# A change to a kernel

A Trainium2 kernel in raw Bass. Each change is traced through the code before it is run; then its result is given, and at the end why.

## The inputs

From the reference program:

~~~python
D_MODEL = 1024
BATCH = 1
SEQ = 256
DEPTH = 2
GRID_W = 64
CTX_LEN = 256
EPS = 1e-6
A_HEADS = 4
A_HEAD_DIM = 128
A_WIDTH = A_HEADS * A_HEAD_DIM
SHORT_CONV_W = 5
DELTA_CHUNK = 64
B_Q_HEADS = 8
B_KV_HEADS = 2
B_HEAD_DIM = 64
B_GROUP = B_Q_HEADS // B_KV_HEADS
B_WIDTH = B_Q_HEADS * B_HEAD_DIM
B_KV_WIDTH = B_KV_HEADS * B_HEAD_DIM
ROPE_AXIS_PAIRS = B_HEAD_DIM // 4
ROPE_THETA = 10000.0
Q_BLOCK = 128
OFF_Z_A = 3 * A_WIDTH
OFF_BA_A = OFF_Z_A + A_WIDTH
OFF_Q_B = OFF_BA_A + 4 * A_HEADS
OFF_K_B = OFF_Q_B + B_WIDTH
OFF_V_B = OFF_K_B + B_KV_WIDTH
HYB_IN_WIDTH = OFF_V_B + B_KV_WIDTH
MIX_WIDTH = A_WIDTH + B_WIDTH
CONF_WIDTH = D_MODEL
CONF_KERNEL = 31
FFN_HIDDEN = ((8 * D_MODEL + 3 * 256 - 1) // (3 * 256)) * 256
N_EVEN = (DEPTH + 1) // 2
N_ODD = DEPTH // 2
F32 = jnp.float32
DEPTH_2 = 4
N_MIXERS = 3
ALPHA = (2.0 * DEPTH_2) ** 0.25
BETA = (8.0 * DEPTH_2) ** -0.25
LN_EPS = 1e-5
HEAD_NORM_EPS = 1e-6
HGRN_EXPAND = 128
HGRN_DK = HGRN_EXPAND
def setup_inputs(seed=0):
    out = dict(first_inputs(seed))
    for name, value in second_inputs(seed + 1).items():
        if name != "x":
            out[name + "_2"] = value
    return out
def setup_inputs(seed=0):
    import zlib
    import numpy as np
    out = dict(_drawn_inputs(seed))
    spreads = {}
    factors = {'g_ffn_post': 2.836,
     'hyb_out_norm': 3.832,
     'hyb_q_norm': 8.0,
     'hyb_k_norm': 8.0,
     'conf_b_in': 8.0,
     'conf_dw_b': 5.493,
     'conf_ln_g': 3.162,
     'conf_ln_b': 8.0,
     'conf_b_out': 5.935,
     'hgrn_norm_w_2': 8.0,
     'hgrn_lb_logits_2': 6.299,
     'mlstm_norm_w_2': 8.0,
     's5_a_re_2': 64.0,
     's5_a_im_2': 63.272,
     's5_log_dt_2': 64.0,
     's5_b_re_2': 64.0,
     's5_b_im_2': 64.0,
     's5_c_re_2': 64.0,
     's5_c_im_2': 64.0}
    for name, (base, spread) in spreads.items():
        noise = np.random.default_rng([zlib.crc32(name.encode()), seed]).standard_normal(out[name].shape)
        drawn = base * np.exp(spread * noise) if base else spread * noise
        out[name] = __import__('jax').numpy.asarray(drawn.astype(out[name].dtype))
    for name, factor in factors.items():
        out[name] = (out[name] * factor).astype(out[name].dtype)
    return out
~~~

## The kernel

This version passes the check below. Parts that the changes do not touch are left out, as marked.

~~~python
from contextlib import ExitStack
import numpy as np
import concourse.bass as bass
from concourse import mybir
F32 = mybir.dt.float32
F32R = mybir.dt.float32r
U32 = mybir.dt.uint32
ALU = mybir.AluOpType
ACT = mybir.ActivationFunctionType
AXX = mybir.AxisListType.X
P = 128
D = 1024
KC = D // P
T = 256
TT = T // P
FFN = 2816
FC = FFN // P
COND = 6 * D // P
# ... lines 19 to 31 left out
CONV_C = 31
PAD_C = CONV_C // 2
# ... lines 34 to 68 left out
def columns_of(table):
    at, out = 0, {}
# ... lines 71 to 74 left out
VEC_AT, VEC_N = columns_of(VECTORS)
CONST_AT, CONST_N = columns_of(CONSTANTS)
class Signal:
    def __init__(self, sem):
        self.sem, self.count = sem, 0
    def events(self, n):
        first = self.count + 1
        self.count += n
        return [(self.sem, first + i) for i in range(n)]
    def event(self):
        return self.events(1)[0]
class Chain:
    def __init__(self, eng, sem):
        self.eng, self.sem, self.count = eng, sem, 0
    def link(self, ins):
        self.count += 1
        ins.then_inc(self.sem, 1)
        self.eng.wait_ge(self.sem, self.count)
    def step(self, ins, behind):
        self.count += 1
        ins.then_inc(self.sem, 1)
        if self.count > behind:
            self.eng.wait_ge(self.sem, self.count - behind)
class Job:
    def __init__(self, ap, before, full, free):
        self.ap, self.before, self.full, self.free = ap, before, full, free
class Weights:
# ... lines 102 to 104 left out
        self.at, self.release = 0, False
        self.split_slabs = []
        self.count = 0
# ... lines 108 to 114 left out
    def next(self, pe):
        i = self.at
        self.release = i > 0
        self.at += 1
        if i in self.split_slabs:
            s = self.split_slabs.index(i)
            pe.wait_ge(self.split_done, s + 1)
            return self.parts[:, s % SPLITS, 0, :], self.parts[:, s % SPLITS, 1, :]
        pe.wait_ge(self.loaded[i % RING], 16 * (i // RING + 1))
        return self.ring[:, i % RING, :],
# ... lines 125 to 140 left out
    def split_through(self, dve, last):
        while self.split_to < len(self.split_slabs) and self.split_slabs[self.split_to] <= last:
            s = self.split_to
            i = self.split_slabs[s]
            for half in range(2):
                cols = slice(half * SLAB // 2, (half + 1) * SLAB // 2)
                dve.wait_ge(self.rounded, 2 * s + half + 1)
# ... lines 148 to 151 left out
    def matmul(self, pe, *args, **kw):
        mm = pe.matmul(*args, **kw)
        if self.release:
            mm.then_inc(self.used, 1)
            self.release = False
        return mm
# ... lines 158 to 162 left out
class Core:
    def __init__(self, nc, ctx, vec_dram, const_dram):
# ... lines 165 to 167 left out
        def sem(name):
# ... lines 169 to 180 left out
        with nc.sbuf_tensor("work", [P, self.work_n], F32) as work:
# ... lines 182 to 189 left out
        self.loaded = [sem(f"slab_loaded{i}") for i in range(RING)]
        self.used = sem("slab_used")
        self.consts_loaded = sem("consts_loaded")
        self.act_chain = sem("act_chain")
        self.dve_chain = sem("dve_chain")
        self.pool_chain = sem("pool_chain")
        self.bank_full = [Signal(sem(f"bank{i}_full")) for i in range(BANKS)]
        self.bank_free = [Signal(sem(f"bank{i}_free")) for i in range(BANKS)]
        self.last_free = [None] * BANKS
        self.jobs = 0
        self.counters = {}
        self.sem = sem
        self.weights = Weights(self.ring, weight_parts, self.loaded, self.used, sem("slab_rounded"),
                               sem("slab_split"))
# ... lines 204 to 206 left out
    def counter(self, name):
        if name not in self.counters:
            self.counters[name] = Signal(self.sem(name))
        return self.counters[name]
    def job(self, free=None):
        b = self.jobs % BANKS
        self.jobs += 1
        job = Job(self.psum[:, b, :], self.last_free[b], self.bank_full[b].event(),
                  free or self.bank_free[b].event())
        self.last_free[b] = job.free
        return job
    def take(self, n):
        return [self.job() for _ in range(n)]
    def v(self, name, i=0, n=1, rows=P):
        at = VEC_AT[name][0] + i
        return self.vec[0:rows, at:at + n]
    def c(self, name, i=0, n=None, rows=P):
        at, size = CONST_AT[name]
        n = size if n is None else n
        return self.const[0:rows, at + i:at + i + n]
    def area(self, at, *shape):
        n = 1
        for s in shape:
            n *= s
        assert at + n <= self.work_n, (at, shape)
        flat = self.work[:, at:at + n]
        if len(shape) == 1:
            return flat
        if len(shape) == 2:
            return flat.rearrange("p (a b) -> p a b", b=shape[1])
        return flat.rearrange("p (a b c) -> p a b c", b=shape[1], c=shape[2])
def over_chunks(ap, n):
    return ap.unsqueeze(1).broadcast_to([ap.shape[0], n, ap.shape[1]])
def begin(eng, job):
    if job.before:
        eng.wait_ge(*job.before)
# ... lines 243 to 254 left out
    def gpsimd(self, pool):
        pass
# ... lines 257 to 278 left out
    def gpsimd(self, pool):
        pool.wait_ge(self.k.consts_loaded, 64)
def mod_columns(k, layer, first, n):
    at = 256 + (layer * COND + first) * 2
# ... lines 283 to 285 left out
        mm = k.weights.matmul(pe, out, k.silu_c[:, c, :], slab[:, c, :], start=(c == 0), stop=(c == KC - 1))
# ... lines 287 to 300 left out
class Modulation(Stage):
# ... lines 302 to 307 left out
        self.jobs = [k.job(e) for e in self.taken]
# ... lines 309 to 312 left out
        self.ready = k.counter("modulation_ready").event()
        k.mod_bank_free = self.biased
    def tensor(self, pe):
# ... lines 316 to 322 left out
        for j, job in enumerate(self.jobs):
            begin(pe, job)
            for half in range(2):
                slab = k.weights.next(pe)[0].rearrange("p (k c) -> p k c", k=KC)
# ... lines 327 to 332 left out
        for j, job in enumerate(self.jobs):
# ... lines 334 to 346 left out
class BackgroundModulation:
    def __init__(self, core):
        self.k = core
        self.work = [(0, n) for n in range(MOD_FIRST, COND // 2)] + [(1, n) for n in range(COND // 2)]
        self.full = core.counter("background_row").events(len(self.work))
# ... lines 352 to 354 left out
        self.ready = core.counter("modulation_ready").event()
        self.bank_free = core.mod_bank_free
        self.at = self.act_at = 0
        core.background = self
# ... lines 359 to 364 left out
    def fill(self, pe, pieces, last=None):
        k = self.k
        last = len(self.work) if last is None else last
        while pieces and self.at < 2 * last:
            i, half = divmod(self.at, 2)
# ... lines 370 to 400 left out
def root_inverse(act, chain, out, sums, eps, free=None):
    ins = act.activation(out, sums, ACT.Ln, bias=eps)
# ... lines 403 to 407 left out
    return act.activation(out, out, ACT.Exp, scale=-0.5)
# ... lines 409 to 412 left out
def split_normed(k, dve, out, parts, x, gain, shift, hi_ready, ready, out_ready=None):
# ... lines 414 to 423 left out
class PreNorm(Stage):
    def __init__(self, core, x, x_ready, out, gain, shift, split=False, sq_at=AT_SQ):
        self.x, self.x_ready, self.out, self.gain, self.shift = x, x_ready, out, gain, shift
# ... lines 427 to 433 left out
        self.job = k.job()
# ... lines 435 to 440 left out
        self.ready = k.counter("normed_ready").events(KC)
        self.root_free, k.root_free = k.root_free, self.ready[-1]
    def scalar(self, act):
        for c in range(KC):
            act.wait_ge(*self.x_ready[c])
# ... lines 446 to 477 left out
class OutProjection(Stage):
    def __init__(self, core, x, x_ready, chunks, rms_gain=None, bias=None, ln=None, glu=False, split=False):
        self.x, self.x_ready, self.chunks = x if isinstance(x, tuple) else (x,), x_ready, chunks
# ... lines 481 to 488 left out
        self.gate = k.area(AT_RS, 2, T)
# ... lines 490 to 518 left out
    def columns(self, pe, job, n, tiles):
        k = self.k
        out = job.ap[:, tiles * T:(tiles + 1) * T]
        for c in range(self.chunks):
# ... lines 523 to 531 left out
            if n == 0:
                pe.wait_ge(*self.x_ready[c])
# ... lines 534 to 536 left out
        for j, job in enumerate(self.out_jobs):
# ... lines 538 to 554 left out
    def scalar(self, act):
# ... lines 556 to 578 left out
        if self.glu:
            for c, job in enumerate(self.out_jobs):
# ... lines 581 to 584 left out
                act.activation(self.gate[:, c % 2, :], job.ap[:, T:2 * T], ACT.Sigmoid)\
                   .then_inc(self.gated[c][0], 1)
# ... lines 587 to 597 left out
    def vector(self, dve):
# ... lines 599 to 615 left out
        if self.glu:
            for c, job in enumerate(self.out_jobs):
                k.weights.split_through(dve, self.last_slab[c] + 1)
                dve.wait_ge(*self.gated[c])
# ... lines 620 to 648 left out
class GateUp(Stage):
    def __init__(self, core, x, x_ready):
        self.x, self.x_ready = x, x_ready
# ... lines 652 to 660 left out
        self.ready = k.counter("hidden_ready").events(FC)
        self.jobs = [k.job(free) for free in self.whole]
    def tensor(self, pe):
        k = self.k
        for j, job in enumerate(self.jobs):
            begin(pe, job)
            slab = [s.rearrange("p (k c) -> p k c", k=KC) for s in k.weights.next(pe)]
            for half in range(2):
                for c in range(KC):
                    if j == 0:
                        pe.wait_ge(*self.x_ready[c])
# ... lines 672 to 676 left out
        for j, job in enumerate(self.jobs):
# ... lines 678 to 683 left out
        for j, job in enumerate(self.jobs):
# ... lines 685 to 724 left out
class HybridProjection(Stage):
# ... lines 726 to 746 left out
        self.jobs = [k.job(free) for free in self.taken]
# ... lines 748 to 750 left out
        self.conv_ready = k.counter("conv_ready").events(12)
# ... lines 752 to 768 left out
    def tensor(self, pe):
# ... lines 770 to 775 left out
        for job, name in zip(self.gate_jobs, ("hyb_beta_w", "hyb_g_w")):
# ... lines 777 to 781 left out
        for n, (job, (_, tokens, _)) in enumerate(zip(self.jobs, self.chunks)):
            begin(pe, job)
            if n % 2 == 0:
                slab = k.weights.next(pe)[0].rearrange("p (k c) -> p k c", k=KC)
# ... lines 786 to 803 left out
    def scalar(self, act):
# ... lines 805 to 814 left out
        act.activation(self.g, g_job.ap[0:8, 0:T2], ACT.Identity, bias=dt_bias).then_inc(g_job.free[0], 1)
        act.wait_ge(*g_job.free)
        act.activation(k.cols[0:8, 0, 0:1], k.v("hyb_a_log", rows=8), ACT.Exp).then_inc(self.gate_linear[0], 1)
        k.act.link(act.activation(self.g_abs, self.g_abs, ACT.Exp, scale=-1.0))
        act.activation(self.g_abs, self.g_abs, ACT.Ln, bias=k.eps[0:8, 2:3]).then_inc(self.gate_exp[0], 1)
        act.wait_ge(*self.pad_clear)
        def silu(n):
            act.wait_ge(*self.convolved[n])
            x = self.chunks[n][0]
            act.activation(x, x, ACT.Silu).then_inc(self.conv_ready[n][0], 1)
        for n, (job, (x, tokens, kind)) in enumerate(zip(self.jobs, self.chunks)):
# ... lines 826 to 838 left out
        for i, (x, _, scale) in enumerate(self.heads):
            n = x.shape[1]
            if i < 8:
                act.wait_ge(*self.conv_ready[i])
# ... lines 843 to 848 left out
            act.activation(self.rs[i], self.sum_jobs[i].ap[:, 0:n], ACT.Ln, bias=k.eps[:, 0:1],
                           scale=scale).then_inc(self.log_ready[i][0], 1)
            for b, (members, roots) in enumerate(self.batches):
                if i == members[-1]:
                    act.wait_ge(*self.log_ready[i])
                    act.activation(roots, roots, ACT.Exp, scale=-0.5).then_inc(self.root_exp[b][0], 1)
# ... lines 855 to 900 left out
class HybridAttention(Stage):
# ... lines 902 to 926 left out
    def tensor(self, pe):
# ... lines 928 to 934 left out
        for u in range(len(self.units) + 1):
            if u < len(self.units):
                j, half, t = self.units[u]
# ... lines 938 to 984 left out
    def vector(self, dve):
        k = self.k
        for u in range(len(self.units) + 1):
# ... lines 988 to 996 left out
            if u >= 2 and u % 2 == 0:
                m = u // 2 - 1
                j, half, _ = self.units[u - 1]
# ... lines 1000 to 1003 left out
class DeltaColumns(Stage):
# ... lines 1005 to 1007 left out
        self.job = k.job(self.turned)
# ... lines 1009 to 1011 left out
        self.ready = k.counter("delta_columns").event()
    def tensor(self, pe):
# ... lines 1014 to 1016 left out
        for n in range(4):
            for i, x in enumerate((k.hyb.beta, k.hyb.g)):
                mm = pe.transpose(self.job.ap[:, i * 32 + n * 8:i * 32 + n * 8 + 8], x[:, n * P:(n + 1) * P],
                                  k.c("ident", 0, 8, rows=8))
# ... lines 1021 to 1023 left out
        for n in range(4):
            for d, tri in enumerate(("upto", "from_")):
                at = n * 8 + d * 4
                mm = pe.matmul(self.sum_job.ap[:, at:at + 4], k.c(tri), k.cols[:, C_G, at:at + 4],
# ... lines 1028 to 1045 left out
class Delta(Stage):
# ... lines 1047 to 1049 left out
    def setup(self):
        k = self.k
        s = self.seq
        self.gb, self.l, self.x, self.xt, self.qs = (
            k.area(at, 4, A_HEADS, P) for at in (H_GB, H_L, H_X, H_XT, H_QS))
# ... lines 1055 to 1071 left out
        self.x_ready = k.counter("inverse_x").events(4 * len(LEVELS))
        self.xt_ready = k.counter("inverse_xt").events(4 * len(LEVELS))
        self.level_jobs = {}
        for l in range(len(LEVELS)):
            for g in range(4):
                self.level_jobs[l, g, "q"] = k.job(self.q_ready[4 * l + g])
            for g in range(4):
                self.level_jobs[l, g, "x"] = k.job(self.x_ready[4 * l + g])
# ... lines 1080 to 1084 left out
        for g in range(4):
            self.w_jobs.append(k.job(self.w_ready[g]))
            self.u_jobs.append(k.job(self.u_ready[g]))
# ... lines 1088 to 1101 left out
        for i, (step, _, _) in enumerate(self.steps):
            zero = s == 0 and step == 0
            last = s == 1 and step == 1
            self.ws_jobs.append(None if zero else k.job(self.v_new[i]))
            self.kv_jobs.append(None if last else k.job(self.s_new[i]))
        if s == 1:
            self.out_jobs = k.take(TT)
    def tensor(self, pe):
        k, s = self.k, self.seq
        if s == 0:
            pe.wait_ge(*k.hyb.conv_ready[11])
            pe.wait_ge(*k.hyb.normed[7])
        for i, (job, src) in enumerate(zip(self.tok_jobs, (self.kf, self.kf, self.vf, self.vf))):
            begin(pe, job)
            at = s * T + (i % 2) * P
            for h in range(A_HEADS):
                mm = pe.transpose(job.ap[:, h * P:(h + 1) * P], src[:, h, at:at + P], k.c("ident"))
            mm.then_inc(job.full[0], 1)
        for g, (d, t) in enumerate(self.groups):
            begin(pe, self.gb_jobs[g])
            for h in range(A_HEADS):
                col = k.cols[:, C_G, (s * TT + t) * 8 + d * 4 + h:(s * TT + t) * 8 + d * 4 + h + 1]
                mm = pe.matmul(self.gb_jobs[g].ap[:, h * P:(h + 1) * P], col.broadcast_to([P, P]),
# ... lines 1125 to 1132 left out
        for l in range(len(LEVELS)):
# ... lines 1134 to 1145 left out
            for g in range(4):
                pe.wait_ge(*self.q_ready[4 * l + g])
                if l > 0:
                    pe.wait_ge(*self.x_ready[4 * (l - 1) + g])
# ... lines 1150 to 1176 left out
        for i, (step, d, t) in enumerate(self.steps):
            g = d * TT + t
            if self.ws_jobs[i] is not None:
# ... lines 1180 to 1183 left out
                for h in range(A_HEADS):
                    mm = pe.matmul(self.ws_jobs[i].ap[:, h * P:(h + 1) * P], self.qs[:, g, h, :],
                                   self.state[:, self.state_of(step), d * 4 + h, :], start=True, stop=True)
# ... lines 1187 to 1195 left out
        if s == 1:
            pe.wait_ge(*self.v_new[3])
            for t in range(TT):
                begin(pe, self.out_jobs[t])
                for h in range(A_HEADS):
                    out = self.out_jobs[t].ap[:, h * P:(h + 1) * P]
                    for d in range(DIRS):
                        g, step = d * TT + t, (t if d == 0 else 1 - t)
# ... lines 1204 to 1206 left out
                        pe.matmul(out, self.state[:, step, d * 4 + h, :], self.gb[:, g, h, :],
# ... lines 1208 to 1210 left out
    def state_of(self, step):
        return step if self.seq == 1 else 0
    def scalar(self, act):
# ... lines 1214 to 1216 left out
        for i, job in enumerate(self.tok_jobs):
            act.wait_ge(*job.full)
            dst = (self.kt, self.vt)[i // 2][:, i % 2, :, :]
            act.activation(dst, banked(job), ACT.Identity).then_inc(self.tok_ready[i][0], 1)
        for g in range(4):
            act.wait_ge(*self.gb_jobs[g].full)
            act.activation(self.gb[:, g, :, :], banked(self.gb_jobs[g]), ACT.Identity)\
               .then_inc(self.gb_ready[g][0], 1)
        for g in range(4):
            act.wait_ge(*self.diff[g])
            act.activation(self.l[:, g, :, :], self.l[:, g, :, :], ACT.Exp, scale=-1.0).then_inc(self.decay[g][0], 1)
        for l in range(len(LEVELS)):
            for g in range(4):
# ... lines 1230 to 1234 left out
                act.activation(self.qs[:, g, :, :], banked(job), ACT.Identity).then_inc(self.q_ready[n][0], 1)
                if g % 2:
                    k.background.take(act, 1)
        for g in range(4):
            act.wait_ge(*self.w_jobs[g].full)
            act.wait_ge(*self.level_jobs[len(LEVELS) - 1, g, "xt"].full)
            act.activation(self.qs[:, g, :, :], banked(self.w_jobs[g]), ACT.Copy, scale=-1.0)\
               .then_inc(self.w_ready[g][0], 1)
            act.wait_ge(*self.u_jobs[g].full)
            act.activation(self.x[:, g, :, :], banked(self.u_jobs[g]), ACT.Identity).then_inc(self.u_ready[g][0], 1)
# ... lines 1245 to 1252 left out
    def vector(self, dve):
# ... lines 1254 to 1256 left out
        def col(row, g, h):
            d, t = self.groups[g]
            at = (s * TT + t) * 8 + d * 4 + h
            return k.cols[:, row, at:at + 1]
        def four(mask):
            return mask.unsqueeze(1).broadcast_to([P, A_HEADS, P])
# ... lines 1263 to 1268 left out
        for g in range(4):
# ... lines 1270 to 1275 left out
            for x in (self.x, self.xt):
                ins = dve.tensor_copy(x[:, g, :, :], four(k.c("ident")))
# ... lines 1278 to 1289 left out
        for l in range(len(LEVELS)):
            mask(l, 2)
            mask(l, 3)
            for g in range(4):
                for which, x, ready in (("x", self.x, self.x_ready), ("xt", self.xt, self.xt_ready)):
# ... lines 1295 to 1310 left out
        for g, (d, t) in enumerate(self.groups):
            last = (P - 1) * (1 - d)
            at = (s * TT + t) * 8 + d * 4
            dve.tensor_tensor(k.cols[:, C_TAIL, g * 4:g * 4 + 4], self.gb[:, g, :, last],
                              k.cols[:, C_GC, at:at + 4], ALU.subtract)
# ... lines 1316 to 1341 left out
        for i, (step, d, t) in enumerate(self.steps):
# ... lines 1343 to 1351 left out
            if self.kv_jobs[i] is not None:
# ... lines 1353 to 1355 left out
                src = self.state_of(step)
                dst = 0 if s == 0 else step + 1
# ... lines 1358 to 1367 left out
class DeltaReadout(Stage):
# ... lines 1369 to 1377 left out
        self.jobs = k.take(TT)
        self.root = k.counter("readout_root").events(TT)
        self.ready = k.counter("readout_ready").events(TT)
# ... lines 1381 to 1386 left out
    def scalar(self, act):
        for t in range(TT):
            job = self.delta.out_jobs[t]
            act.wait_ge(*job.full)
            act.activation(self.o[:, t, :, :].rearrange("p h c -> p (h c)"), job.ap[:, :], ACT.Identity)\
# ... lines 1392 to 1397 left out
            act.activation(flat, self.jobs[t].ap[:, :], ACT.Ln, bias=self.k.eps[:, 0:1], scale=1.0 / P)\
               .then_inc(self.jobs[t].free[0], 1)
            act.wait_ge(*self.jobs[t].free)
            act.activation(flat, flat, ACT.Exp, scale=-0.5).then_inc(self.root[t][0], 1)
# ... lines 1402 to 1409 left out
            k.dve.link(dve.scalar_tensor_tensor(self.o[:, t, :, :], self.o[:, t, :, :], k.v("hyb_out_norm"),
                                                self.sq[:, t, :, :], ALU.mult, ALU.mult))
            dve.tensor_tensor(mix[:, 0:A_HEADS, t * P:(t + 1) * P], self.o[:, t, :, :],
                              z[:, :, t * P:(t + 1) * P], ALU.mult).then_inc(self.ready[t][0], 1)
        dve.wait_ge(*self.ready[-1])
class BackgroundEnd(Stage):
    def tensor(self, pe):
        self.k.background.finish(pe)
    def vector(self, dve):
        self.k.background.vector(dve)
    def scalar(self, act):
        self.k.background.take(act, 2 * len(self.k.background.work))
def hybrid(k):
    background = BackgroundModulation(k)
    k.weights.reserve(MOD_EARLY, False)
    projection = HybridProjection(k)
    k.weights.reserve(len(background.work) - MOD_EARLY, False)
    stages = [projection, HybridAttention(k), DeltaColumns(k), Delta(k, 0), Delta(k, 1)]
    stages += [DeltaReadout(k, stages[-1]), BackgroundEnd(k)]
    mix_ready = [stages[-2].ready[-1]] * A_HEADS + [k.attention_out[-1]] * B_PAIRS
    return stages + [OutProjection(k, k.area(H_MIX, KC, T), mix_ready, KC, rms_gain=k.coef[:, 2, :])]
MIXERS["hybrid"] = hybrid
# ... lines 1432 to 1438 stand in the diff
        super().__init__(core)
    def setup(self):
        k = self.k
        self.u = k.area(F_U, KC, T + 2 * PAD_C)
        self.conv = k.area(F_C, KC, T)
# ... lines 1444 to 1510 stand in the diff
                    ins = dve.tensor_scalar(acc, src, w, k.v("conf_dw_b", c), ALU.mult, ALU.add)
                elif j == 1:
# ... lines 1513 to 1524 stand in the diff
        super().__init__(core)
    def setup(self):
        k = self.k
        self.sq, self.rs = k.area(AT_SQ, KC, T), k.area(AT_RS, T)
        self.mean_job = k.job()
        self.var_job = k.job()
        self.centred = k.counter("centred").event()
        self.squared = k.counter("squared").events(KC)
        self.root = k.counter("root_ready").event()
        self.scaled = k.counter("norm_scaled").event()
        self.ready = k.counter("conf_act").events(KC)
        self.root_free, k.root_free = k.root_free, self.scaled
    def tensor(self, pe):
        for job, src, ready in ((self.mean_job, self.x, self.x_ready), (self.var_job, self.sq, self.squared)):
            begin(pe, job)
            for c in range(KC):
                pe.wait_ge(*ready[c])
                mm = pe.matmul(job.ap[:, 0:T], self.k.c("mean"), src[:, c, :], start=(c == 0), stop=(c == KC - 1))
            mm.then_inc(job.full[0], 1)
    def scalar(self, act):
        k = self.k
# ... lines 1546 to 1552 left out
        for c in range(KC):
            act.activation(self.x[:, c, :], self.x[:, c, :], ACT.Silu, bias=k.v("conf_ln_b", c),
                           scale=k.v("conf_ln_g", c)).then_inc(self.ready[c][0], 1)
    def vector(self, dve):
        dve.wait_ge(*self.mean_job.full)
        for c in range(KC):
            dve.wait_ge(*self.x_ready[c])
# ... lines 1560 to 1564 left out
def conformer(k):
# ... lines 1566 to 1568 left out
    norm = ConformerNorm(k, conv.conv, conv.conv_ready)
# ... lines 1570 to 1580 left out
def project_columns(k, pe, x, x_ready, jobs):
    for j, job in enumerate(jobs):
        begin(pe, job)
        slab = [s.rearrange("p (k c) -> p k c", k=KC) for s in k.weights.next(pe)]
        for half in range(2):
            for c in range(KC):
                if j == 0:
                    pe.wait_ge(*x_ready[c])
                mm = k.weights.product(pe, job.ap[:, half * T:(half + 1) * T],
                                       [s[:, c, half * P:(half + 1) * P] for s in slab],
                                       [part[:, c, :] for part in x], c == 0, c == KC - 1)
        mm.then_inc(job.full[0], 1)
def project_tokens(k, pe, x, jobs):
    for job in jobs:
        begin(pe, job)
        slab = [s.rearrange("p (k c) -> p k c", k=KC) for s in k.weights.next(pe)]
        for t in range(TT):
            for c in range(KC):
                mm = k.weights.product(pe, job.ap[:, t * 256:(t + 1) * 256],
                                       [part[:, c, t * P:(t + 1) * P] for part in x],
                                       [s[:, c, :] for s in slab], c == 0, c == KC - 1)
# ... lines 1602 to 1604 left out
class HgrnIn(Stage):
# ... lines 1606 to 1608 left out
    def setup(self):
        k = self.k
        self.x_ready = k.parts_ready
        self.slab0 = k.weights.reserve(16, True)
        self.q, self.kk, self.b = (k.area(at, KC, T) for at in (M_Q, M_K, M_B))
# ... lines 1614 to 1619 left out
        self.jobs = [k.job(e) for e in self.q_ready + self.f_taken + self.v_ready + self.g_ready]
# ... lines 1621 to 1630 left out
        self.ready = k.counter("decay_cumulated").event()
        self.small = k.cols[:, :, :].rearrange("p a b -> p (a b)")
    def tensor(self, pe):
        k = self.k
        x = k.x_parts[:, 0], k.x_parts[:, 1]
        project_columns(k, pe, x, self.x_ready, self.jobs[0:8])
        project_tokens(k, pe, x, self.jobs[8:12])
        project_columns(k, pe, x, self.x_ready, self.jobs[12:16])
    def scalar(self, act):
# ... lines 1640 to 1651 left out
        for j in range(4):
            round_to(4 + j + 1)
            act.wait_ge(*self.jobs[4 + j].full)
            act.activation(self.raw[:, 2 * j:2 * j + 2, :], pair(self.jobs[4 + j]), ACT.Identity)\
               .then_inc(self.f_taken[j][0], 1)
            act.wait_ge(*self.f_taken[j])
        k.act.link(act.activation(self.kk, self.raw, ACT.Sigmoid, scale=-1.0))
        round_to(9)
        k.act.link(act.activation(self.soft, self.raw, ACT.Abs))
        k.act.link(act.activation(self.soft, self.soft, ACT.Exp, scale=-1.0))
# ... lines 1662 to 1664 left out
        if self.layer:
            act.wait_ge(*self.dist)
            k.act.link(act.activation(self.soft, self.soft, ACT.Abs))
            k.act.link(act.activation(self.soft, self.soft, ACT.Exp, scale=-1.0))
            round_to(12)
            act.activation(self.soft, self.soft, ACT.Ln, bias=k.eps[:, 2:3]).then_inc(self.log_sum[0], 1)
        for j in range(4):
            round_to(8 + j + 1)
            act.wait_ge(*self.jobs[8 + j].full)
            act.activation(self.v[:, :, j * 256:(j + 1) * 256], pair(self.jobs[8 + j]), ACT.Identity)\
# ... lines 1675 to 1739 left out
class HgrnAttention(Stage):
    def __init__(self, core, src):
        self.src = src
        super().__init__(core)
    def setup(self):
# ... lines 1745 to 1752 left out
        self.jobs = []
        self.taken = k.counter("pairs_taken").events(2 + 4 * (n - 1))
        for l in range(n):
            at = 0 if l == 0 else 2 + 4 * (l - 1)
            self.jobs.append([k.job(e) for e in self.taken[at:at + (2 if l == 0 else 4)]])
# ... lines 1758 to 1762 left out
        self.ready = k.counter("mixer_ready").events(4)
# ... lines 1764 to 1790 left out
        for j, job in enumerate(self.out_jobs):
# ... lines 1792 to 1799 left out
        for j, job in enumerate(self.sum_jobs):
# ... lines 1801 to 1804 left out
    def scalar(self, act):
# ... lines 1806 to 1811 left out
        for j, job in enumerate(self.out_jobs):
            act.wait_ge(*job.full)
            act.activation(out[:, 2 * j:2 * j + 2, :], pair(job), ACT.Identity).then_inc(self.out_ready[j][0], 1)
            act.activation(sq[:, 2 * j:2 * j + 2, :], pair(job), ACT.Square).then_inc(self.sq_ready[j][0], 1)
        for j, job in enumerate(self.sum_jobs):
            act.wait_ge(*job.full)
            flat = self.e[:, 0, j * 512:(j + 1) * 512]
            act.activation(flat, job.ap[:, :], ACT.Ln, bias=k.eps[:, 0:1], scale=1.0 / P).then_inc(job.free[0], 1)
        for j, job in enumerate(self.sum_jobs):
            act.wait_ge(*job.free)
            flat = self.e[:, 0, j * 512:(j + 1) * 512]
            act.activation(flat, flat, ACT.Exp, scale=-0.5).then_inc(self.root[j][0], 1)
    def gpsimd(self, pool):
        pool.wait_ge(*self.src.x_ready[-1])
        pool.memset(self.att, 0.0).then_inc(self.cleared[0], 1)
    def vector(self, dve):
# ... lines 1828 to 1834 left out
        def exponents(l):
# ... lines 1836 to 1839 left out
            ref = src[:, :, 0, b - 1:b].broadcast_to([P, KC * T // (2 * b), b])
# ... lines 1841 to 1868 left out
    def take(self, dve, l):
        k = self.k
        at = 0 if l == 0 else 2 + 4 * (l - 1)
        if l == 0:
            dve.wait_ge(*self.cleared)
        for j, job in enumerate(self.jobs[l]):
            dve.wait_ge(*job.full)
            data = job.ap[:, :].rearrange("p (h c) -> p h c", c=P)
            if l >= 2:
                dve.wait_ge(*self.taken[at + j - 4])
            if l == 0:
                ins = dve.tensor_copy(self.att[:, 4 * j:4 * j + 4, 1, :], data)
            else:
                b = H_LEVELS[l]
                mask = k.c("upper_pairs", LEVELS.index(b) * P, P) if b else k.c("ident")
                mask = mask.bitcast(U32).unsqueeze(1).broadcast_to([P, 4, P])
                h = 4 * (j // 2)
                ins = dve.copy_predicated(self.att[:, h:h + 4, 2 * (j % 2), :], mask, data)
            ins.then_inc(self.taken[at + j][0], 1)
            if l == len(H_LEVELS) - 1:
                dve.wait_ge(*self.taken[at + j])
def hgrn(layer):
    def make(k):
        src = HgrnIn(k, layer)
        att = HgrnAttention(k, src)
        ready = [att.ready[c // 2] for c in range(KC)]
# ... lines 1895 to 1904 left out
class MlstmIn(Stage):
    def setup(self):
        k = self.k
        self.x_ready = k.parts_ready
# ... lines 1909 to 1917 left out
        self.jobs = [k.job(e) for e in self.qk_taken + self.v_ready + self.o_ready]
# ... lines 1919 to 1925 left out
    def tensor(self, pe):
        k = self.k
        for job, name in zip(self.gate_jobs, ("mlstm_i_w", "mlstm_f_w")):
            begin(pe, job)
            w = k.v(name, 0, KC * 8).rearrange("p (k c) -> p k c", k=KC)
            for c in range(KC):
                pe.wait_ge(*self.x_ready[c])
# ... lines 1933 to 1935 left out
        project_columns(k, pe, x, self.x_ready, self.jobs[0:4])
        project_tokens(k, pe, x, self.jobs[4:8])
        project_columns(k, pe, x, self.x_ready, self.jobs[8:12])
# ... lines 1939 to 2006 left out
class MlstmAttention(Stage):
    def __init__(self, core, src):
        self.src = src
# ... lines 2010 to 2034 left out
        self.ready = k.counter("mixer_ready").events(4)
    def tensor(self, pe):
        k, src = self.k, self.src
# ... lines 2038 to 2066 left out
        for j, job in enumerate(self.sum_jobs):
# ... lines 2068 to 2071 left out
    def scalar(self, act):
# ... lines 2073 to 2089 left out
        for j, job in enumerate(self.sum_jobs):
# ... lines 2091 to 2093 left out
        for j, job in enumerate(self.sum_jobs):
            act.wait_ge(*job.full)
            flat = sq[:, j * 512:(j + 1) * 512]
            act.activation(flat, job.ap[:, :], ACT.Ln, bias=k.eps[:, 0:1], scale=1.0 / P).then_inc(job.free[0], 1)
        for j, job in enumerate(self.sum_jobs):
            act.wait_ge(*job.free)
            flat = sq[:, j * 512:(j + 1) * 512]
            act.activation(flat, flat, ACT.Exp, scale=-0.5).then_inc(self.root[j][0], 1)
# ... lines 2102 to 2144 left out
    src = MlstmIn(k)
    att = MlstmAttention(k, src)
    ready = [att.ready[c // 2] for c in range(KC)]
# ... lines 2148 to 2158 left out
class S5In(Stage):
    def setup(self):
        k = self.k
        self.x_ready = k.h_ready
# ... lines 2163 to 2165 left out
        self.jobs = [k.job(e) for e in self.u_ready]
# ... lines 2167 to 2171 left out
        self.ready = k.counter("decay_cumulated").event()
    def tensor(self, pe):
        project_columns(self.k, pe, (self.k.h,), self.x_ready, self.jobs)
    def scalar(self, act):
# ... lines 2176 to 2178 left out
        act.dma_start(k.area(S_BC, 4096), k.s5_bc).then_inc(self.loaded.sem, 16)
# ... lines 2180 to 2184 left out
        act.activation(c[:, R_COS, :], c[:, R_TH, :], ACT.Sin, scale=0.5).then_inc(self.sin_ready[0], 1)
# ... lines 2186 to 2189 left out
    def vector(self, dve):
        k, c, link = self.k, self.k.cols, self.k.dve.link
        are, aim = k.v("s5_a_re", 0, S5_TILES), k.v("s5_a_im", 0, S5_TILES)
        mult, add, sub = ALU.mult, ALU.add, ALU.subtract
# ... lines 2194 to 2220 left out
        dve.wait_ge(self.loaded.sem, 16)
# ... lines 2222 to 2240 left out
class S5Scan(Stage):
    def __init__(self, core, src):
        self.src = src
# ... lines 2244 to 2258 left out
        self.ready = k.counter("mixer_ready_act").events(KC)
# ... lines 2260 to 2265 left out
    def tensor(self, pe):
# ... lines 2267 to 2269 left out
        pe.wait_ge(self.src.loaded.sem, 16)
# ... lines 2271 to 2293 left out
    def y_sem(self, w):
        return self.y_jobs[w // 4].full[0] if w % 4 == 3 else self.k.counter("s5_states_used").sem
    def states_used(self, w):
        if w % 4 == 3:
            return self.y_jobs[w // 4].full
        return (self.k.counter("s5_states_used").sem, w - w // 4 + 1)
    def scalar(self, act):
        k = self.k
        for i in range(S5_TILES):
# ... lines 2303 to 2310 left out
            act.activation(self.table[:, i % 2, 0, :], self.table[:, i % 2, 0, :], ACT.Identity,
                           bias=k.eps[:, 2:3], scale=-2.0).then_inc(self.table_ready[i][0], 1)
# ... lines 2313 to 2315 left out
    def gpsimd(self, pool):
        k = self.k
        pool.wait_ge(*self.src.ready)
        for i in range(S5_TILES):
            if i >= 2:
                pool.wait_ge(*self.sin_done[i - 2])
            x, n = self.phase[:, i % 2, 0, :], self.phase[:, i % 2, 1, :]
            turns = k.cols[:, R_DT, i:i + 1].broadcast_to([P, T])
            k.pool.link(pool.tensor_tensor(x, k.c("time"), turns, ALU.mult))
            k.pool.link(pool.tensor_scalar(n, x, ROUND, ROUND, ALU.add, ALU.subtract))
            pool.tensor_tensor(x, x, n, ALU.subtract).then_inc(self.phase_ready[i][0], 1)
    def vector(self, dve):
        k, link = self.k, self.k.dve.link
# ... lines 2329 to 2358 left out
    src = S5In(k)
# ... lines 2360 to 2384 left out
def program(nc, stream, vec, const, x, ctx_x, s5_bc, out, which):
    n_slabs = stream.shape[0]
    with ExitStack() as ctx:
# ... lines 2388 to 2392 left out
        stored = k.sem("stored")
        eps_ready = k.sem("eps_ready")
# ... lines 2395 to 2501 left out
def pack_s5(i):
    b = np.zeros((P, KC, 2, P), np.float32)
    c = np.zeros((P, 2, S5_TILES, 32), np.float32)
    for part, (wb, wc) in enumerate(((i["s5_b_re_2"][0], i["s5_c_re_2"][0]), (i["s5_b_im_2"][0], i["s5_c_im_2"][0]))):
        for g in range(GROUPS):
            chunk, row = g // 8, (g % 8) * S5_CH
            half = g % 2
# ... lines 2509 to 2563 left out
~~~

## The check

Each version is built for the chip and then run in the instruction-level simulator with its race detector on. The run must end, and the outputs must be finite and agree with the reference within bounds. A version can fail by a data race, a semaphore race, a deadlock, NaN or inf, wrong values, a read of memory that it has not written, or a refusal by the build. The simulator fills memory that was never written with NaN and refuses most reads of bytes that still belong to an earlier tile.

## Change 1, to the kernel above

~~~diff
--- before.py
+++ after.py
@@ -1432,7 +1432,8 @@
 F_U = AT_HID
 F_C = F_U + KC * (T + 2 * PAD_C)
 F_G = F_C + KC * T
-POOL_TAPS = 7
+PE_TAPS = 8
+DVE_TAPS = CONV_C - PE_TAPS
 class ConformerIn(Stage):
     def __init__(self, core, x, x_ready):
         self.x, self.x_ready = x, x_ready
@@ -1444,67 +1445,72 @@
         self.gate = k.area(F_G, 2, T)
         k.weights.reserve(KC, False)
         self.odd = k.area(F_G + 2 * T, T)
-        self.pool_sum = k.area(F_G + 3 * T, 2, T)
-        self.tap = k.area(F_G + 5 * T, 2, T)
-        self.pool_ready = k.counter("pool_conv").events(KC)
+        self.taps = k.area(F_G + 3 * T, 2, PE_TAPS, P)
+        self.taps_ready = k.counter("conf_taps").events(KC)
         self.edges = k.counter("pad_clear").event()
         self.gated = k.counter("conf_gate").events(KC)
         self.ready = k.counter("conf_u").events(KC)
         self.conv_ready = k.counter("convolved").events(KC)
-        self.jobs = [k.job(e) for e in self.ready]
+        self.jobs, self.tap_jobs = [], []
+        for c in range(KC + 1):
+            if c < KC:
+                self.jobs.append(k.job(self.ready[c]))
+            if c >= 1:
+                self.tap_jobs.append(k.job(self.conv_ready[c - 1]))
     def tensor(self, pe):
         k = self.k
-        for j, job in enumerate(self.jobs):
-            begin(pe, job)
-            slab = k.weights.next(pe)[0].rearrange("p (k c) -> p k c", k=KC)
-            for half in range(2):
-                for c in range(KC):
-                    if j == 0:
-                        pe.wait_ge(*self.x_ready[c])
-                    mm = k.weights.matmul(pe, job.ap[:, half * T:(half + 1) * T],
-                                          slab[:, c, half * P:(half + 1) * P], self.x[:, c, :],
-                                          start=(c == 0), stop=(c == KC - 1))
-            mm.then_inc(job.full[0], 1)
+        for j in range(KC + 1):
+            if j < KC:
+                job = self.jobs[j]
+                begin(pe, job)
+                slab = k.weights.next(pe)[0].rearrange("p (k c) -> p k c", k=KC)
+                for half in range(2):
+                    for c in range(KC):
+                        if j == 0:
+                            pe.wait_ge(*self.x_ready[c])
+                        mm = k.weights.matmul(pe, job.ap[:, half * T:(half + 1) * T],
+                                              slab[:, c, half * P:(half + 1) * P], self.x[:, c, :],
+                                              start=(c == 0), stop=(c == KC - 1))
+                mm.then_inc(job.full[0], 1)
+            if j >= 1:
+                c, job = j - 1, self.tap_jobs[j - 1]
+                begin(pe, job)
+                pe.wait_ge(*self.taps_ready[c])
+                pe.wait_ge(*self.ready[c])
+                for i in range(PE_TAPS):
+                    at = DVE_TAPS + i
+                    mm = pe.matmul(job.ap[:, 0:T], self.taps[:, c % 2, i, :], self.u[:, c, at:at + T],
+                                   start=(i == 0), stop=(i == PE_TAPS - 1))
+                mm.then_inc(job.full[0], 1)
+    def make_taps(self, act, c):
+        k = self.k
+        if c >= 2:
+            act.wait_ge(*self.tap_jobs[c - 2].full)
+        for i in range(PE_TAPS):
+            ins = act.activation(self.taps[:, c % 2, i, :], k.c("ident"), ACT.Identity,
+                                 scale=k.v("conf_dw_w", (DVE_TAPS + i) * KC + c))
+        ins.then_inc(self.taps_ready[c][0], 1)
     def scalar(self, act):
         k = self.k
+        self.make_taps(act, 0)
         for j, job in enumerate(self.jobs):
             act.wait_ge(*job.full)
             if j >= 2:
                 act.wait_ge(*self.ready[j - 2])
             act.activation(self.gate[:, j % 2, :], job.ap[:, T:2 * T], ACT.Sigmoid,
                            bias=k.v("conf_b_in", KC + j)).then_inc(self.gated[j][0], 1)
-    def gpsimd(self, pool):
-        k = self.k
-        for c in range(KC):
-            pool.wait_ge(*self.ready[c])
-            if c >= 2:
-                pool.wait_ge(*self.conv_ready[c - 2])
-            acc = self.pool_sum[:, c % 2, :]
-            for i in range(POOL_TAPS):
-                j = CONV_C - POOL_TAPS + i
-                src, w = self.u[:, c, j:j + T], k.v("conf_dw_w", j * KC + c).broadcast_to([P, T])
-                if i == 0:
-                    k.pool.step(pool.tensor_tensor(acc, src, w, ALU.mult), behind=1)
-                else:
-                    tap = self.tap[:, i % 2, :]
-                    k.pool.link(pool.tensor_tensor(tap, src, w, ALU.mult))
-                    ins = pool.tensor_tensor(acc, acc, tap, ALU.add)
-                    if i < POOL_TAPS - 1:
-                        k.pool.step(ins, behind=1)
-            ins.then_inc(self.pool_ready[c][0], 1)
+            if j + 1 < KC:
+                self.make_taps(act, j + 1)
     def vector(self, dve):
         k = self.k
         dve.memset(self.u[:, :, 0:PAD_C], 0.0)
         dve.memset(self.u[:, :, PAD_C + T:], 0.0).then_inc(self.edges[0], 1)
         dve.wait_ge(*self.edges)
+        self.gate_chunk(dve, 0)
         for c in range(KC):
-            job = self.jobs[c]
-            dve.wait_ge(*self.gated[c])
-            dve.scalar_tensor_tensor(self.u[:, c, PAD_C:PAD_C + T], job.ap[:, 0:T], k.v("conf_b_in", c),
-                                     self.gate[:, c % 2, :], ALU.add, ALU.mult).then_inc(self.ready[c][0], 1)
             dve.wait_ge(*self.ready[c])
             sums = (self.conv[:, c, :], self.odd)
-            for j in range(CONV_C - POOL_TAPS):
+            for j in range(DVE_TAPS):
                 w = k.v("conf_dw_w", j * KC + c)
                 src, acc = self.u[:, c, j:j + T], sums[j % 2]
                 if j == 0:
@@ -1513,12 +1519,17 @@
                     ins = dve.tensor_scalar(acc, src, w, None, ALU.mult)
                 else:
                     ins = dve.scalar_tensor_tensor(acc, src, w, acc, ALU.mult, ALU.add)
-                k.dve.step(ins, behind=0 if j == CONV_C - POOL_TAPS - 1 else 1)
+                k.dve.step(ins, behind=1)
+            if c + 1 < KC:
+                self.gate_chunk(dve, c + 1)
             k.dve.link(dve.tensor_tensor(sums[0], sums[0], sums[1], ALU.add))
-            dve.wait_ge(*self.pool_ready[c])
-            dve.tensor_tensor(sums[0], sums[0], self.pool_sum[:, c % 2, :], ALU.add)\
+            dve.wait_ge(*self.tap_jobs[c].full)
+            dve.tensor_tensor(sums[0], sums[0], self.tap_jobs[c].ap[:, 0:T], ALU.add)\
                .then_inc(self.conv_ready[c][0], 1)
-            dve.wait_ge(*self.conv_ready[c])
+    def gate_chunk(self, dve, c):
+        dve.wait_ge(*self.gated[c])
+        dve.scalar_tensor_tensor(self.u[:, c, PAD_C:PAD_C + T], self.jobs[c].ap[:, 0:T], self.k.v("conf_b_in", c),
+                                 self.gate[:, c % 2, :], ALU.add, ALU.mult).then_inc(self.ready[c][0], 1)
 class ConformerNorm(Stage):
     def __init__(self, core, x, x_ready):
         self.x, self.x_ready = x, x_ready
~~~

### Trace

1. The hunks in order.
 - `POOL_TAPS = 7` becomes `PE_TAPS = 8`, `DVE_TAPS = 23`.
 - `setup`: `pool_sum` and `tap` go. `taps` [2, 8, 128] at `F_G + 3 * T`, `taps_ready` and `tap_jobs` come, with banks taken alternately with `jobs`.
 - `tensor`: after the projection for chunk j, eight matmuls for chunk j-1 go into a tap bank.
 - `make_taps` on ScalarE writes scaled identities. `scalar` calls it for 0, then for j+1.
 - `gpsimd` body removed, with its waits on `ready` and `conv_ready[c-2]`.
 - `vector`: gating moves to `gate_chunk`, one chunk ahead. The tap loop runs to 23, the last step changes from `behind=0` to `behind=1`, the Pool sum is replaced by a PSUM read, and the wait on `conv_ready[c]` is dropped.

2. Tap coverage. VectorE takes j = 0..22 and TensorE takes j = 23..30, 31 in all. The last source slice is `self.u[:, c, 30:286]`, and u has 256 + 2·15 = 286 columns. Bounds hold. `conf_dw_b` is added once, at j = 0. `ident` scaled per partition is diagonal, so the transposed stationary operand equals itself and the product is w·u per channel.

3. Bank order. Jobs are taken P0, P1, T0, P2, T1, ..., P7, T6, T7. The tensor loop does j=0: P0; j=1: P1, T0; j=7: P7, T6; j=8: T7. The two orders match, so the counts on each bank's `full` semaphore match. A projection bank is freed by `ready[c]`, the VectorE gating, which itself waited on `gated[c]`, so the ScalarE read of the upper half is finished too. A tap bank is freed by `conv_ready[c]`, attached to the add that reads it. Each output [128, 256] fp32 is 1 KiB of a 2 KiB bank, and `start` is set on the first of its eight matmuls. Legal.

4. Does the alternation deadlock? ScalarE: taps 0, gate 0, taps 1, gate 1, taps 2 (waits T0 full), gate 2, taps 3 (waits T1 full). T0 needs P1 before it on the queue, `taps_ready[0]` and `ready[0]`. `ready[0]` needs gate 0. All precede taps 2. Middle trip: taps 5 waits T3 full, and T3 needs P4, taps 3 and `ready[3]`. VectorE gates chunk 3 during c = 2, after its final wait on T1 in c = 1 and before its wait on T2. No cycle. Last: `make_taps(7)` follows gate 6 and waits T5, which needs P6 and `ready[5]`. T7 needs `taps_ready[7]` and `ready[7]`, issued in VectorE's c = 6. Closed.

5. Reuse of `taps` and `gate`. Half c%2 of `taps` is rewritten only behind `tap_jobs[c - 2].full`, the last of that job's matmuls, and the Trainium skill's tensor-engine page says matmuls complete in program order. `gate` half j%2 is rewritten behind `ready[j - 2]`. `taps_ready` sits on the eighth activation; the eight go through one strict FIFO queue. Both close.

6. Does TensorE read unwritten pads of u? The right pad memset increments `edges`, and VectorE waits on it before `gate_chunk(dve, 0)`, whose `ready[0]` TensorE waits on. Later `ready` values follow that. The right pad is covered.

7. First writer of the `taps` area. `make_taps(act, 0)` now writes before any wait in this stage. The area ends at `F_G` + 768 + 2048 = `F_G` + 2816 floats, against `F_G` + 1792 before. Its map neighbours and `work_n` are left out, so this stays open. An earlier hidden activation in that region would have been consumed before the residual that ScalarE awaits in `PreNorm` through `act.wait_ge(*self.x_ready[c])`, which favours the write.

8. Now the VectorE accumulators. `sums` is (`conv[c]`, `odd`). In `step`, the instruction increments the chain, then `self.eng.wait_ge(self.sem, self.count - behind)`. Let the chain stand at n before chunk 0. Tap j=0 brings it to n+1, waiting n; j=1 brings n+2, waiting n+1; so j=2, which reads `sums[0]`, issues after tap 0 completed. Middle: j=12 follows the wait for n+11, tap 10's increment. Two alternating accumulators make `behind=1` sufficient inside the loop.

9. The end of the loop. j=21 writes `odd`, increment n+22. j=22 writes `sums[0]`, increment n+23, and the wait after it is for n+22. Tap 21 is known finished; tap 22 is not. The old expression `behind=0 if j == CONV_C - POOL_TAPS - 1 else 1` waited for the last one. Next comes `k.dve.link(dve.tensor_tensor(sums[0], sums[0], sums[1], ALU.add))`, which reads and overwrites `sums[0]`. `link` waits only after its own instruction has been issued, for n+24.

10. Does anything between them supply the wait? For c < 7, `gate_chunk` waits on `gated[c+1]`, a ScalarE increment dependent on a projection and on `ready[c-1]`, none of which follows tap 22 of chunk c. Its `scalar_tensor_tensor` increments `ready[c+1]`, but that is awaited only at the top of the next trip. An instruction stands between, and nothing orders by semaphore. For c = 7, `if c + 1 < KC` is false: 7 + 1 = 8, so tap 22 and the add are adjacent VectorE instructions with no wait that covers tap 22.

11. Does queue order suffice? The Trainium skill's VectorE page states that the DRAIN does not make a same-engine read-after-write safe: without a semaphore, a reader directly behind the writer saw the last columns stale. It reports that one intervening op removed the staleness, which describes c = 0..6 on silicon but leaves c = 7 exposed. All of `conv[7]`, 256 columns, is both written by tap 22 and read by the add.

12. The dropped `dve.wait_ge(*self.conv_ready[c])`. The next chunk's j=0 writes another conv row; j=1 writes `odd`, whose reader was the linked add. The norm waits on `x_ready[c]`. That removal closes.

13. Weighing. Banks, counts, taps and queue order fit. Unseen space is a minor doubt. The missing completion wait between tap 22 and the add occurs on every schedule, possibly already at c = 0 and surely adjacent at c = 7. The forecast is a data race on `conv`, reported before any value comparison.

Verdict before the run: it fails with a data race (chance of passing: 8 in 100).

### Result

The version failed with a data race.

~~~text
RaceCondition: Single-core race (core 0)
READ(work) without proper synchronization with prior op WRITE(work) which is DVE instruction #829, but this READ is only synchronized with DVE instructions through #828.
Prior Instruction I-22407 : DVE TensorScalarPtr wait:S[dve_chain]>=127 out=[dt.float32@work_set+8944:[[25600, 128], [1, 256]]] in=[dt.float32@work_set+6678:[[25600, 128], [1, 256]], dt.float32@vectors_set+561:[[1101, 128], [1, 1]], dt.float32@work_set+8944:[[25600, 128], [1, 256]]] op0=AluOpType.mult reverse0=False op1=AluOpType.add reverse1=False apply_transpose=False is_tensor_scalar_addr=False is_scalar_tensor_tensor=True is_tensor_tensor_scan=False negate_second_output=False  update:S[dve_chain]++1
Current Instruction I-22411 : DVE TensorTensor out=[dt.float32@work_set+8944:[[25600, 128], [1, 256]]] in=[dt.float32@work_set+8944:[[25600, 128], [1, 256]], dt.float32@work_set+11504:[[25600, 128], [1, 256]]] op=AluOpType.add  update:S[dve_chain]++1
~~~

## Trying a fix

Step 9 found it. #829, updating `dve_chain`, is tap 22 on `conv[0]` (8944, source 6678); `odd` is 11504. The unsynchronized read is the add, covered only through #828, tap 21. Chunk 0 already races, despite `gate_chunk`. The last step must wait for its own increment.

~~~diff
--- before.py
+++ after.py
@@ -1520,5 +1520,5 @@
                 else:
                     ins = dve.scalar_tensor_tensor(acc, src, w, acc, ALU.mult, ALU.add)
-                k.dve.step(ins, behind=1)
+                k.dve.step(ins, behind=0 if j == DVE_TAPS - 1 else 1)
             if c + 1 < KC:
                 self.gate_chunk(dve, c + 1)
~~~

With `behind=0` at j = 22, VectorE waits for n+23 before the add, in every chunk including 7. The wait adds no increment, and tap 22 depends on nothing issued later, so no count or cycle changes. The `taps` area was already written for chunks 0 and 1 without complaint. What could still be hidden is a race in later chunks or over bytes that later stages reuse; the traced orders make that unlikely. Chance of passing: 88 in 100.

The patched version passed the check.

The run confirms that waiting for tap 22's own increment removes the race in the simulator; the patched version was not run on a chip. The patch cures the fault. "The last step must wait for its own increment" is too strong: a wait for that count between `gate_chunk` and the add would also do. The place chosen also holds `gate_chunk` in chunks 0 to 6 until tap 22 completes, an order that the add does not need.

## Why change 1 failed

The deciding rule is that VectorE's DRAIN does not make a same-engine read-after-write safe without a semaphore. It is on the Trainium skill's VectorE page, and the check enforces it. Before the change, `behind=0` on the last tap protected the add.

On a chip (not run), that page measured one intervening op removing the staleness, as `gate_chunk` supplies for chunks 0 to 6. At chunk 7 the two instructions are adjacent, so tail columns may be read stale.

The trace in hindsight. Steps 9 and 10 decided it, and both hold. Step 13 hedged with "possibly already at c = 0"; the checker met it there. Step 7 rested on left-out lines and a guess about earlier consumption. The message gives a row of 25600 floats, and its address for `odd` puts `F_G` at 10992, so the area ends at 13808, within the row. The patched version settles, for the simulator, the early `taps` write, the bank order, the deadlock question and the dropped `conv_ready` wait.

To carry over. When a chained VectorE loop has its last lag changed from 0 to 1, check that a wait covering the last result's own increment stands before its first reader. An unrelated instruction moved in between supplies no semaphore order and may be missing on the last trip.
